# A change to a kernel

A Trainium2 kernel in Tile. Each change is traced through the code before it is run; then its result is given, and at the end why.

## The inputs

From the reference program:

~~~python
D_MODEL = 1024
BATCH = 1
SEQ = 256
DEPTH = 1
D_MIX = D_MODEL
D_A = D_MIX // 2
D_B = D_MIX - D_A
HEAD_CH = 64
N_HEADS_A = D_A // HEAD_CH
N_HEADS_B = D_B // HEAD_CH
CONV_A_WIDTH = 3
CONV_B_WIDTH = 31
D_IN = 3 * D_A + 2 * D_B
N_GROUPS = 4
EXPERTS_PER_GROUP = 8
N_EXPERTS = N_GROUPS * EXPERTS_PER_GROUP
TOP_K_IN_GROUP = 2
D_EXPERT = D_MODEL // 2
EPS = 1e-6
kernel_name = "hybrid_shortconv_conformer_hmoe_encoder"
_drawn_inputs = setup_inputs
def setup_inputs(seed: int = 0) -> dict:
    key = jax.random.key(seed)
    ks = jax.random.split(key, 20)
    f32 = jnp.float32
    nrm = lambda k, shape, scale: jax.random.normal(k, shape, f32) * scale
    L = DEPTH
    return {
        "x": jax.random.normal(ks[0], (BATCH, SEQ, D_MODEL), f32),
        "norm_mix_g": 1.0 + nrm(ks[1], (L, D_MODEL), 0.02),
        "w_in": nrm(ks[2], (L, D_MODEL, D_IN), D_MODEL ** -0.5),
        "conv_a_w": nrm(ks[3], (L, CONV_A_WIDTH, D_A), CONV_A_WIDTH ** -0.5),
        "conv_b_w": nrm(ks[4], (L, CONV_B_WIDTH, D_B), CONV_B_WIDTH ** -0.5),
        "conv_b_bias": nrm(ks[5], (L, D_B), 0.02),
        "ln_b_g": 1.0 + nrm(ks[6], (L, D_B), 0.02),
        "ln_b_b": nrm(ks[7], (L, D_B), 0.02),
        "beta_a": 1.0 + nrm(ks[8], (L, D_A), 0.02),
        "beta_b": 1.0 + nrm(ks[9], (L, D_B), 0.02),
        "w_out": nrm(ks[10], (L, D_MIX, D_MODEL), D_MIX ** -0.5),
        "norm_ffn_g": 1.0 + nrm(ks[11], (L, D_MODEL), 0.02),
        "w_route_group": nrm(ks[12], (L, D_MODEL, N_GROUPS), D_MODEL ** -0.5),
        "b_route_group": nrm(ks[13], (L, N_GROUPS), 0.01),
        "w_route_expert": nrm(ks[14], (L, D_MODEL, N_EXPERTS), D_MODEL ** -0.5),
        "b_route_expert": nrm(ks[15], (L, N_EXPERTS), 0.01),
        "w1": nrm(ks[16], (L, N_EXPERTS, D_MODEL, D_EXPERT), D_MODEL ** -0.5),
        "w3": nrm(ks[17], (L, N_EXPERTS, D_MODEL, D_EXPERT), D_MODEL ** -0.5),
        "w2": nrm(ks[18], (L, N_EXPERTS, D_EXPERT, D_MODEL), D_EXPERT ** -0.5),
        "norm_final_g": 1.0 + nrm(ks[19], (D_MODEL,), 0.02),
    }
def setup_inputs(seed=0):
    import zlib
    import numpy as np
    out = dict(_drawn_inputs(seed))
    spreads = {}
    factors = {'ln_b_g': 3.265,
     'ln_b_b': 3.61,
     'beta_a': 3.465,
     'beta_b': 3.23,
     'norm_ffn_g': 2.863,
     'b_route_group': 8.0,
     'b_route_expert': 4.232,
     'norm_final_g': 2.838}
    for name, (base, spread) in spreads.items():
        noise = np.random.default_rng([zlib.crc32(name.encode()), seed]).standard_normal(out[name].shape)
        drawn = base * np.exp(spread * noise) if base else spread * noise
        out[name] = __import__('jax').numpy.asarray(drawn.astype(out[name].dtype))
    for name, factor in factors.items():
        out[name] = (out[name] * factor).astype(out[name].dtype)
    return out
~~~

## The kernel

This version passes the check below. Lines that stand in the diff are not repeated here, as marked.

~~~python
from contextlib import ExitStack
import concourse.bass as bass
import concourse.tile as tile
from concourse import mybir
from concourse.bass import ds
# ... lines 6 to 11 stand in the diff
AF = mybir.ActivationFunctionType
OP = mybir.AluOpType
AX = mybir.AxisListType
PSUM = bass.MemoryType.PSUM
P = 128
T = 256
D = 1024
KD = D // P
CM = 512
NB = CM // P
E_ALL = 32
GRP = 4
EPG = E_ALL // GRP
F = 512
KF = F // P
CAP = 64
EPS = 1e-6
NEG = -1e30
BIG = 1024.0
RING = 20
WA, WB = 3, 31
HALO = (WB - 1) // 2
@with_exitstack
def encoder_kernel(ctx, tc, x, norm_mix_g, w_in, conv_a_w, conv_b_w, conv_b_bias, ln_b_g, ln_b_b,
                   beta_a, beta_b, w_out, norm_ffn_g, w_route_group, b_route_group,
                   w_route_expert, b_route_expert, w1, w3, w2, norm_final_g, out):
    nc = tc.nc
    PE, V, S, G = nc.tensor, nc.vector, nc.scalar, nc.gpsimd
    ring = ctx.enter_context(tc.tile_pool(name="ring", bufs=RING))
# ... lines 41 to 46 stand in the diff
    COL = {"i": 0, "b": 1, "c": 2, "v": 3, "g": 4}
    for name in "gvcib":
        c0 = COL[name] * CM
# ... lines 50 to 56 stand in the diff
    w2_v = w2[0].rearrange("e (p k) d -> e p k d", k=KF)
    for pr in range(E_ALL // 2):
        for nm, wv, hk in (("w1", w1_v, 4), ("w3", w3_v, 4), ("w2", w2_v, 2)):
            for h in range(2):
# ... lines 61 to 123 stand in the diff
    G.iota(ioe, pattern=[[1, E_ALL]], base=0, channel_multiplier=0, allow_small_or_imprecise_dtypes=True)
    gid = cst.tile([P, GRP, EPG], FT, name="gid")
    G.iota(gid, pattern=[[1, GRP], [0, EPG]], base=0, channel_multiplier=0,
           allow_small_or_imprecise_dtypes=True)
# ... lines 128 to 148 stand in the diff
        for k in range(KD):
            o = pt[k // 2][:, (k % 2) * T + h * P:(k % 2) * T + h * P + P]
            PE.matmul(o, xk[:, k], dg[:, h], start=True, stop=True)
    for k in range(KD):
        o = pt[k // 2][:, (k % 2) * T:(k % 2) * T + T]
        if k % 2:
# ... lines 155 to 357 stand in the diff
    iotab = iota
    def onehot(pr, sc):
        g = wk.tile([P, 2, 2 * CAP], FT, name="gt", bufs=3)
        for h in range(2):
            for e in range(2):
                n = 2 * pr + e
                V.tensor_scalar(g[:, h, e * CAP:(e + 1) * CAP], iotab, pm[:, h, n:n + 1], sc(h, n),
                                op0=OP.is_equal, op1=OP.mult)
        return g
    def gather(pr):
        g = onehot(pr, lambda h, n: r2[:, h:h + 1])
        xg = wk.tile([P, KD, 2 * CAP], FT, name="xg")
        for q in range(2):
            p = ps.tile([P, 4, P], FT, name="gp", tag="mm")
            for k in range(4):
                for h in range(2):
                    xk = x1[:, h].rearrange("p (d k) -> p k d", k=KD)
                    PE.matmul(p[:, k], xk[:, 4 * q + k], g[:, h], start=(h == 0), stop=(h == 1))
            V.tensor_tensor(xg[:, 4 * q:4 * q + 4], p,
                            g2[:, 4 * q:4 * q + 4, None].to_broadcast([P, 4, P]), op=OP.mult)
        return xg
    xgs = {0: gather(0)}
    w12 = cst.tile([P, 2, 2], FT, name="w12")
    pe_ = cst.tile([P, 2, GRP], FT, name="pe_")
    psel = cst.tile([P, 2], FT, name="psel")
    ngm = cst.tile([P, 2], FT, name="ngm")
    nem = cst.tile([P, 2], FT, name="nem")
    V.tensor_scalar(ngm, gm[:, :, 0], -1.0, None, op0=OP.mult)
    V.tensor_scalar(nem, em[:, :, 0], -1.0, None, op0=OP.mult)
    for h in range(2):
        S.activation(pe_[:, h], lg[:, h, 0:GRP], AF.Exp, bias=ngm[:, h:h + 1], accum_out=psel[:, h:h + 1])
        S.activation(w12[:, h], em[:, h, 0:2], AF.Exp, bias=nem[:, h:h + 1])
    wsum = cst.tile([P, 2], FT, name="wsum")
    V.tensor_tensor(wsum, w12[:, :, 0], w12[:, :, 1], op=OP.add)
    V.tensor_tensor(wsum, wsum, psel, op=OP.mult)
# ... lines 393 to 400 stand in the diff
    PE.matmul(cnt, ones_bf, mb[:, 1], start=False, stop=True)
    cmax = cst.tile([P, 1], FT, name="cmax")
    V.tensor_reduce(out=cmax, in_=cnt, axis=AX.X, op=OP.max)
    cint = cst.tile([P, 1], I32, name="cint")
    V.tensor_copy(cint, cmax)
    accm = acc_tiles()
    NP = E_ALL // 2
    def spread(pr):
        g = onehot(pr, lambda h, n: cw[:, h, n:n + 1])
        p = ps.tile([P, 2, P], FT, name="gwp", tag="mm")
        for h in range(2):
            PE.transpose(p[:, h], g[:, h], ident)
        gw = wk.tile([P, 2, P], FT, name="gw")
        S.copy(gw, p)
        return gw
    def hidden(pr):
        xg = xgs.pop(pr)
        hs = []
        for nm in ("w1", "w3"):
            p = ps.tile([P, F], FT, name="ph", tag="h")
            for k in range(KD):
                for e in range(2):
                    w = tiles[nm, 2 * pr + e, k // 4]
                    PE.matmul(p[e * CAP:(e + 1) * CAP], xg[:, k, e * CAP:(e + 1) * CAP], w[:, k % 4],
                              start=(k == 0), stop=(k == KD - 1))
            hs.append(p)
            if nm == "w1":
                sl = wk.tile([P, F], FT, name="sl", bufs=1)
                S.activation(sl, p, AF.Silu)
        a = wk.tile([P, F], FT, name="a")
        V.tensor_tensor(a, hs[1], sl, op=OP.mult)
        return a
    def turn(a):
        p = ps.tile([P, KF, P], FT, name="tp", tag="mm")
        ak = a.rearrange("p (f k) -> p k f", k=KF)
        for k in range(KF):
            PE.transpose(p[:, k], ak[:, k], ident)
        at = wk.tile([P, KF, P], FT, name="at")
        V.tensor_copy(at, p)
        return at
    def down(pr, at):
        ys = []
        for nh in range(2):
            p = ps.tile([P, 512], FT, name="yp", tag="mm")
            for k in range(KF):
                for e in range(2):
                    w = tiles["w2", 2 * pr + e, k // 2]
                    PE.matmul(p[e * CAP:(e + 1) * CAP], at[:, k, e * CAP:(e + 1) * CAP],
                              w[:, k % 2, nh * 512:(nh + 1) * 512], start=(k == 0), stop=(k == KF - 1))
            ysb = wk.tile([P, 512], FT, name="ysb", bufs=3)
            S.copy(ysb, p)
            ys.append(ysb)
        return ys
    def combine(pr, gw, ys):
        for h in range(2):
            for nh in range(2):
                PE.matmul(accm[h][nh], gw[:, h], ys[nh], start=(pr == 0), stop=(pr == NP - 1))
    def general():
        top = nc.values_load(cint[0:1, 0:1], min_val=0, max_val=T)
        with tc.If(top > CAP):
            cr = wk.tile([P, 2, E_ALL], FT, name="cr", bufs=1)
            V.tensor_scalar(cr, pm, float(CAP), None, op0=OP.is_ge)
            V.tensor_tensor(cr, cr, cw, op=OP.mult)
            cr2 = wk.tile([P, 2, E_ALL], FT, name="cr2", bufs=1)
            tT = ring.tile([P, KD, T], FT, name="tT", tag="wt")
            dg2 = wk.tile([P, 2, P], FT, name="dg2", bufs=1)
            for h in range(2):
                V.tensor_scalar(dg2[:, h], ident, r2[:, h:h + 1], None, op0=OP.mult)
                xk = x1[:, h].rearrange("p (d k) -> p k d", k=KD)
                for k in range(KD):
                    p = ps.tile([P, P], FT, name="ftp", tag="mm")
                    PE.matmul(p, xk[:, k], dg2[:, h], start=True, stop=True)
                    V.tensor_scalar(tT[:, k, h * P:(h + 1) * P], p, g2[:, k:k + 1], None, op0=OP.mult)
            with tc.For_i(0, E_ALL) as e:
                def fetch(wv, k, n):
                    ts = []
                    for h in range(2):
                        t = ring.tile([P, 2048], FT, name="ft", tag="wt")
                        tv = t.rearrange("p (a b) -> p a b", b=n)
                        nc.sync.dma_start(out=tv, in_=wv[ds(e, 1)][0][:, h * (k // 2):(h + 1) * (k // 2), :])
                        ts.append(tv)
                    return ts
                f1 = fetch(w1_v, KD, F)
                f3 = fetch(w3_v, KD, F)
                f2 = fetch(w2_v, KF, D)
                for h in range(2):
                    hs = []
                    for f in (f1, f3):
                        p = ps.tile([P, F], FT, name="fh", tag="h")
                        for k in range(KD):
                            PE.matmul(p, tT[:, k, h * P:(h + 1) * P], f[k // 4][:, k % 4],
                                      start=(k == 0), stop=(k == KD - 1))
                        hs.append(p)
                    sl = wk.tile([P, F], FT, name="sl", bufs=1)
                    S.activation(sl, hs[0], AF.Silu)
                    a = wk.tile([P, F], FT, name="a")
                    V.scalar_tensor_tensor(a, hs[1], cr[:, h, 0:1], sl, op0=OP.mult, op1=OP.mult)
                    at = turn(a)
                    for nh in range(2):
                        p = ps.tile([P, 512], FT, name="fy", tag="mm")
                        for k in range(KF):
                            PE.matmul(p, at[:, k], f2[k // 2][:, k % 2, nh * 512:(nh + 1) * 512],
                                      start=(k == 0), stop=(k == KF - 1))
                        sl_ = slice(nh * 512, (nh + 1) * 512)
                        V.tensor_tensor(x1[:, h, sl_], p, x1[:, h, sl_], op=OP.add)
                V.tensor_copy(cr2[:, :, 0:E_ALL - 1], cr[:, :, 1:E_ALL])
                V.tensor_copy(cr[:, :, 0:E_ALL - 1], cr2[:, :, 0:E_ALL - 1])
# ... lines 508 to 516 stand in the diff
            gfb = ring.tile([P, 2048], FT, name="gfb", tag="wt")[:, 0:D]
            for nh in range(2):
# ... lines 519 to 533 stand in the diff
        for nh in range(2):
            sl = slice(nh * 512, (nh + 1) * 512)
            V.tensor_tensor(x1[:, h, sl], accm[h][nh], x1[:, h, sl], op=OP.add)
        jk = wk.tile([P, KD, 2 * CAP], FT, name="xg")
        S.activation(jk.rearrange("p a b -> p (a b)"), x1[:, h], AF.Square, accum_out=ss[:, h:h + 1])
        S.activation(r2[:, h:h + 1], ss[:, h:h + 1], AF.Sqrt, bias=epst, scale=1.0 / D)
        V.reciprocal(r2[:, h:h + 1], r2[:, h:h + 1])
        V.scalar_tensor_tensor(x1[:, h], x1[:, h], r2[:, h:h + 1], gfb, op0=OP.mult, op1=OP.mult)
        nc.sync.dma_start(out=ov[:, h], in_=x1[:, h])
_INS = ["x", "norm_mix_g", "w_in", "conv_a_w", "conv_b_w", "conv_b_bias", "ln_b_g", "ln_b_b",
        "beta_a", "beta_b", "w_out", "norm_ffn_g", "w_route_group", "b_route_group",
        "w_route_expert", "b_route_expert", "w1", "w3", "w2", "norm_final_g"]
_OUTS = [((1, 256, 1024), "float32")]
def kernel(**inputs):
    import numpy as _np
    import concourse.bacc as _bacc
    import concourse.tile as _tile
    from concourse.bass_utils import run_bass_kernel_spmd as _run
    nc = _bacc.Bacc("TRN2", target_bir_lowering=False, num_devices=1)
    arrays, args = {}, []
    for name in _INS:
        a = _np.ascontiguousarray(inputs[name])
        arrays[f"in_{name}_dram"] = a
        args.append(nc.dram_tensor(f"in_{name}_dram", a.shape, mybir.dt.from_np(a.dtype), kind="ExternalInput").ap())
    for i, (shape, dtype) in enumerate(_OUTS):
        dt = mybir.dt.from_np(_np.dtype(dtype))
        args.append(nc.dram_tensor(f"out_{i}_dram", shape, dt, kind="ExternalOutput").ap())
    with _tile.TileContext(nc) as tc:
        encoder_kernel(tc, *args)
    r = _run(nc, [arrays], core_ids=[0])
    got = tuple(r.results[0][f"out_{i}_dram"] for i in range(len(_OUTS)))
    return got[0]
~~~

## The check

Each version is built for the chip and then run in the instruction-level simulator with its race detector on. The run must end, and the outputs must be finite and agree with the reference within bounds. A version can fail by a data race, a semaphore race, a deadlock, NaN or inf, wrong values, a read of memory that it has not written, or a refusal by the build. The simulator fills memory that was never written with NaN and refuses most reads of bytes that still belong to an earlier tile. Tile gives a tile its slot at its first write; tiles of one tag take their slots in the order in which the code first writes them, while other ready work may be reordered; a deadlock over slots is found when the kernel is built. The race detector takes semaphore waits and drains, with what follows from them, as order. Queue order serves between TensorE's matmuls and transposes, except in the row-tile case below; on another engine it does not order a compute instruction's write after an earlier compute instruction's read, whatever the distance. It also counts as data races, when nothing orders them, two engines on one PSUM bank and 32-partition quadrant, reads included; two matmuls from different row tiles of one tiling mode into one bank and quadrant; and two Pool instructions in which different Q7 cores both read or both write the same 16 partitions, the cores being counted from each operand's start partition. A wait on an engine's compute instruction covers its earlier compute instructions. Most reads of SBUF or PSUM bytes last written under another tensor's name are refused, padding included.

## Change 1, to the kernel above

~~~diff
--- before.py
+++ after.py
@@ -6,6 +6,7 @@
 from concourse.masks import make_identity
 from concourse._compat import with_exitstack
 FT = mybir.dt.float32
+FR = mybir.dt.float32r
 BF = mybir.dt.bfloat16
 I32 = mybir.dt.int32
 U32 = mybir.dt.uint32
@@ -41,6 +42,9 @@
     cst = ctx.enter_context(tc.tile_pool(name="cst", bufs=1))
     pacc = ctx.enter_context(tc.tile_pool(name="pacc", bufs=1, space=PSUM))
     ps = ctx.enter_context(tc.tile_pool(name="ps", bufs=2, space=PSUM))
+    mixctx = ExitStack()
+    mx = mixctx.enter_context(tc.tile_pool(name="mx", bufs=1))
+    mx2 = mixctx.enter_context(tc.tile_pool(name="mx2", bufs=2))
     ctx.enter_context(tc.manual_schedule())
     stream = []
     w_in_v = w_in[0].rearrange("(p k) c -> p k c", k=KD)
@@ -50,7 +54,7 @@
         for h in range(2):
             stream.append((("in", name, h), w_in_v[:, 4 * h:4 * h + 4, c0:c0 + CM]))
     w_out_v = w_out[0].rearrange("(b p) d -> p b d", p=P)
-    for j in (2, 3, 0, 1):
+    for j in range(4):
         stream.append((("out", j), w_out_v[:, 2 * j:2 * j + 2, :]))
     w1_v = w1[0].rearrange("e (p k) f -> e p k f", k=KD)
     w3_v = w3[0].rearrange("e (p k) f -> e p k f", k=KD)
@@ -61,63 +65,68 @@
                 for e in (2 * pr, 2 * pr + 1):
                     stream.append(((nm, e, h), wv[e][:, hk * h:hk * (h + 1), :]))
     tiles = {}
-    state = {"next": 0}
-    def load(n=1):
-        for _ in range(n):
-            i = state["next"]
-            if i >= len(stream):
-                return
-            key, src = stream[i]
-            t = ring.tile([P, 2048], FT, name="wt", tag="wt")
-            a = src.shape[1]
-            tv = t.rearrange("p (a b) -> p a b", a=a)
+    live = {"n": 0, "next": 0}
+    def slot(dt=FT, name="wt"):
+        live["n"] += 1
+        assert live["n"] <= RING
+        return ring.tile([P, 2048], dt, name=name, tag="wt")
+    def done(n):
+        live["n"] -= n
+    def fill(upto=None):
+        while live["n"] < RING and live["next"] < (len(stream) if upto is None else upto):
+            key, src = stream[live["next"]]
+            tv = slot().rearrange("p (a b) -> p a b", a=src.shape[1])
             nc.sync.dma_start(out=tv, in_=src)
             tiles[key] = tv
-            state["next"] += 1
+            live["next"] += 1
     x1 = cst.tile([P, 2, D], FT, name="x1")
     xv = x[0].rearrange("(h p) d -> p h d", p=P)
     nc.sync.dma_start(out=x1[:, 0], in_=xv[:, 0])
     nc.sync.dma_start(out=x1[:, 1], in_=xv[:, 1])
-    load(RING)
-    mixctx = ExitStack()
-    mx = mixctx.enter_context(tc.tile_pool(name="mx", bufs=1))
-    mx2 = mixctx.enter_context(tc.tile_pool(name="mx2", bufs=2))
+    fill(14)
     NPR = WB + WA + 5
     R_B, R_A, R_BIAS, R_LG, R_LB, R_BA, R_BB = 0, WB, WB + WA, WB + WA + 1, WB + WA + 2, WB + WA + 3, WB + WA + 4
-    prow = mx.tile([NPR, CM], FT, name="prow")
-    S.dma_start(out=prow[0:WB], in_=conv_b_w[0])
-    S.dma_start(out=prow[R_A:R_A + WA], in_=conv_a_w[0])
-    for r, a in ((R_BIAS, conv_b_bias), (R_LG, ln_b_g), (R_LB, ln_b_b), (R_BA, beta_a), (R_BB, beta_b)):
-        S.dma_start(out=prow[r:r + 1], in_=a)
-    g1 = cst.tile([P, KD], FT, name="g1")
-    S.dma_start(out=g1, in_=norm_mix_g.rearrange("o (p k) -> (o p) k", k=KD))
-    g2 = cst.tile([P, KD], FT, name="g2")
-    S.dma_start(out=g2, in_=norm_ffn_g.rearrange("o (p k) -> (o p) k", k=KD))
-    NR = GRP + E_ALL
-    wr = cst.tile([P, KD, NR], FT, name="wr")
-    S.dma_start(out=wr[:, :, 0:GRP], in_=w_route_group[0].rearrange("(p k) r -> p k r", k=KD))
-    S.dma_start(out=wr[:, :, GRP:NR], in_=w_route_expert[0].rearrange("(p k) r -> p k r", k=KD))
-    brow = cst.tile([1, NR], FT, name="brow")
-    S.dma_start(out=brow[:, 0:GRP], in_=b_route_group)
-    S.dma_start(out=brow[:, GRP:NR], in_=b_route_expert)
     ident = cst.tile([P, P], FT, name="ident")
     make_identity(nc, ident)
+    g1 = cst.tile([P, KD], FT, name="g1")
+    G.dma_start(out=g1, in_=norm_mix_g.rearrange("o (p k) -> (o p) k", k=KD))
+    prow = mx.tile([NPR, CM], FT, name="prow", tag="prow")
+    G.dma_start(out=prow[0:WB], in_=conv_b_w[0])
+    for r, a in ((R_BIAS, conv_b_bias), (R_LG, ln_b_g), (R_LB, ln_b_b), (R_BA, beta_a), (R_BB, beta_b)):
+        G.dma_start(out=prow[r:r + 1], in_=a)
+    G.dma_start(out=prow[R_A:R_A + WA], in_=conv_a_w[0])
+    g2 = cst.tile([P, KD], FT, name="g2")
+    G.dma_start(out=g2, in_=norm_ffn_g.rearrange("o (p k) -> (o p) k", k=KD))
+    g2r = mx.tile([KD, P], FT, name="g2r")
+    G.dma_start(out=g2r, in_=norm_ffn_g.rearrange("o (k p) -> (o k) p", k=KD))
+    NR = 8 + E_ALL
+    wr = cst.tile([P, KD, NR], FT, name="wr")
+    V.memset(wr[:, :, GRP:8], 0.0)
+    G.dma_start(out=wr[:, :, 0:GRP], in_=w_route_group[0].rearrange("(k p) r -> p k r", k=KD))
+    G.dma_start(out=wr[:, :, 8:NR], in_=w_route_expert[0].rearrange("(k p) r -> p k r", k=KD))
+    brow = cst.tile([1, NR], FT, name="brow")
+    V.memset(brow[:, GRP:8], NEG)
+    G.dma_start(out=brow[:, 0:GRP], in_=b_route_group)
+    G.dma_start(out=brow[:, 8:NR], in_=b_route_expert)
     epst = cst.tile([P, 1], FT, name="epst")
     V.memset(epst, EPS)
     onesd = cst.tile([P, P], FT, name="onesd")
     V.memset(onesd, 1.0 / CM)
-    headm = cst.tile([P, P], FT, name="headm")
-    V.memset(headm, 0.0)
+    hsel = cst.tile([P, 2], FT, name="hsel")
+    V.memset(hsel, 0.0)
     for a in range(2):
-        V.memset(headm[64 * a:64 * a + 64, 64 * a:64 * a + 64], 1.0 / 64.0)
+        V.memset(hsel[64 * a:64 * a + 64, a:a + 1], 1.0 / 64.0)
     onerow = cst.tile([1, P], FT, name="onerow")
     V.memset(onerow, 1.0)
+    ones_bf = cst.tile([P, P], BF, name="ones_bf")
+    V.memset(ones_bf, 1.0)
+    ub = mx.tile([P, NB, T + 2 * HALO], FT, name="ub", tag="ub")
+    V.memset(ub[:, :, 0:HALO], 0.0)
+    V.memset(ub[:, :, T + HALO:], 0.0)
     tri = cst.tile([P, P], BF, name="tri")
     G.memset(tri, 1.0)
     G.affine_select(out=tri, in_=tri, compare_op=OP.is_gt, fill=0.0, base=0,
                     pattern=[[1, P]], channel_multiplier=-1)
-    ones_bf = cst.tile([P, P], BF, name="ones_bf")
-    V.memset(ones_bf, 1.0)
     iota = cst.tile([P, CAP], FT, name="iota")
     G.iota(iota, pattern=[[1, CAP]], base=0, channel_multiplier=0, allow_small_or_imprecise_dtypes=True)
     ioe = cst.tile([P, E_ALL], FT, name="ioe")
@@ -128,21 +137,18 @@
     def acc_tiles():
         return [[pacc.tile([P, 512], FT, name=f"acc{a}{b}", tag=f"acc{a}{b}") for b in range(2)]
                 for a in range(2)]
+    hT = mx.tile([P, KD, T], FT, name="hT", tag="hT")
+    junk = hT.rearrange("p k t -> p (k t)")
     ss = cst.tile([P, 2], FT, name="ss")
     r1 = cst.tile([P, 2], FT, name="r1")
-    dg = mx.tile([P, 2, P], FT, name="dg")
-    hT = mx.tile([P, KD, T], FT, name="hT", tag="hT")
+    dg = mx2.tile([P, 2, P], FT, name="dg", tag="sg")
+    S.activation(junk[:, 0:D], x1[:, 0], AF.Square, accum_out=ss[:, 0:1])
+    V.scalar_tensor_tensor(junk[:, D:], x1[:, 1], 1.0, x1[:, 1], op0=OP.mult, op1=OP.mult,
+                           accum_out=ss[:, 1:2])
     for h in range(2):
-        S.activation(hT.rearrange("p k t -> p (k t)")[:, h * D:(h + 1) * D], x1[:, h], AF.Square,
-                     accum_out=ss[:, h:h + 1])
         S.activation(r1[:, h:h + 1], ss[:, h:h + 1], AF.Sqrt, bias=epst, scale=1.0 / D)
         V.reciprocal(r1[:, h:h + 1], r1[:, h:h + 1])
         V.tensor_scalar(dg[:, h], ident, r1[:, h:h + 1], None, op0=OP.mult)
-    prm = cst.tile([P, NB, NPR], FT, name="prm")
-    pp = ps.tile([P, NB, NPR], FT, name="pp", tag="mm")
-    for b in range(NB):
-        PE.transpose(pp[:, b, :], prow[:, b * P:(b + 1) * P], ident[:NPR, :NPR])
-    S.copy(prm, pp)
     pt = [t for row in acc_tiles() for t in row]
     for h in range(2):
         xk = x1[:, h].rearrange("p (d k) -> p k d", k=KD)
@@ -155,203 +161,287 @@
             S.mul(hT[:, k], o, g1[:, k:k + 1])
         else:
             V.tensor_scalar(hT[:, k], o, g1[:, k:k + 1], None, op0=OP.mult)
+    prm = cst.tile([P, NB, NPR], FT, name="prm")
+    pp = ps.tile([P, NB, NPR], FT, name="pp", tag="mm")
+    for b in range(NB):
+        PE.transpose(pp[:, b, :], prow[:, b * P:(b + 1) * P], ident[:NPR, :NPR])
+    V.tensor_copy(prm, pp)
+    xhi = slot(FR, "xhi").rearrange("p (k t) -> p k t", k=KD)
+    xlo = slot(FR, "xlo").rearrange("p (k t) -> p k t", k=KD)
+    hi = {}
+    def split_x():
+        S.copy(xhi, hT)
+        G.tensor_tensor(xlo, hT, xhi.bitcast(FT), op=OP.subtract)
+    def split_w(key):
+        w = tiles[key]
+        h_ = slot(FR, "whi").rearrange("p (a b) -> p a b", a=w.shape[1])
+        S.copy(h_, w)
+        hi[key] = h_
+    def split_lo(key, eng):
+        w = tiles[key]
+        eng.tensor_tensor(w.bitcast(FR), w, hi[key].bitcast(FT), op=OP.subtract)
+    NPJ = [0]
+    def pj_tile():
+        NPJ[0] += 1
+        return ps.tile([P, T], FT, name="pj", tag=("h", "mm")[NPJ[0] % 2])
     def proj(name, b):
-        p = ps.tile([P, T], FT, name="pj", tag="h")
+        p = pj_tile()
+        bs = slice(b * P, (b + 1) * P)
+        if ("in", name, 0) not in hi:
+            for k in range(KD):
+                w = tiles["in", name, k // 4]
+                PE.matmul(p, w[:, k % 4, bs], hT[:, k], start=(k == 0), stop=(k == KD - 1))
+            return p
         for k in range(KD):
-            w = tiles["in", name, k // 4]
-            PE.matmul(p, w[:, k % 4, b * P:(b + 1) * P], hT[:, k], start=(k == 0), stop=(k == KD - 1))
+            w = hi["in", name, k // 4][:, k % 4, bs]
+            PE.matmul(p, w, xhi[:, k], start=(k == 0), stop=False)
+            PE.matmul(p, w, xlo[:, k], start=False, stop=False)
+        for k in range(KD):
+            w = tiles["in", name, k // 4].bitcast(FR)[:, k % 4, bs]
+            PE.matmul(p, w, xhi[:, k], start=False, stop=(k == KD - 1))
         return p
-    ub = mx.tile([P, NB, T + 2 * HALO], FT, name="ub")
-    G.memset(ub[:, :, 0:HALO], 0.0)
-    G.memset(ub[:, :, T + HALO:], 0.0)
     y = mx.tile([P, 2 * NB, T], FT, name="y")
     vb = y[:, NB:, :]
+    cacc = acc_tiles()[0]
+    ready = [False] * NB
     def conv_b():
         for b in range(NB):
+            a = cacc[b // 2][:, (b % 2) * T:(b % 2) * T + T]
             w = lambda j: prm[:, b, R_B + j:R_B + j + 1]
             while not ready[b]:
                 yield False
-            V.tensor_scalar(vb[:, b], ub[:, b, 0:T], w(0), prm[:, b, R_BIAS:R_BIAS + 1],
+            V.tensor_scalar(a, ub[:, b, 0:T], w(0), prm[:, b, R_BIAS:R_BIAS + 1],
                             op0=OP.mult, op1=OP.add)
             yield True
             for j in range(1, WB):
-                V.scalar_tensor_tensor(vb[:, b], ub[:, b, j:j + T], w(j), vb[:, b], op0=OP.mult, op1=OP.add)
+                V.scalar_tensor_tensor(vb[:, b] if j == WB - 1 else a, ub[:, b, j:j + T], w(j), a,
+                                       op0=OP.mult, op1=OP.add)
                 yield True
-    ready = [False] * NB
     taps = conv_b()
     def run_taps(n):
         for _ in range(n):
             if next(taps, False) is False:
                 return
-    sgs = {}
-    def gate(b):
+    def gate_val(b):
         p = proj("g", b)
         sg = mx2.tile([P, T], FT, name="sg")
         S.activation(sg, p, AF.Sigmoid)
-        sgs[b] = sg
-    def val(b):
         p = proj("v", b)
-        V.tensor_tensor(ub[:, b, HALO:HALO + T], p, sgs.pop(b), op=OP.mult)
+        V.tensor_tensor(ub[:, b, HALO:HALO + T], p, sg, op=OP.mult)
         ready[b] = True
-    for b2 in range(2):
-        gate(2 * b2)
-        run_taps(12)
-        gate(2 * b2 + 1)
-        run_taps(12)
-        val(2 * b2)
-        run_taps(12)
-        val(2 * b2 + 1)
-        run_taps(10)
-    load(4)
-    def head_stats(blk):
-        sq = mx2.tile([P, T], FT, name="sq")
-        S.activation(sq, y[:, blk], AF.Square)
-        p = ps.tile([P, T], FT, name="hs", tag="mm")
-        PE.matmul(p, headm, sq, start=True, stop=True)
-        return p
-    def head_scale(blk, p, row):
-        rt = mx2.tile([P, T], FT, name="rt")
-        S.activation(rt, p, AF.Sqrt, bias=epst)
-        V.reciprocal(rt, rt)
-        b = blk % NB
-        V.scalar_tensor_tensor(y[:, blk], y[:, blk], prm[:, b, row:row + 1], rt, op0=OP.mult, op1=OP.mult)
-    def a_block(b):
-        p = proj("c", b)
-        ca = mx2.tile([P, T], FT, name="ca", tag="sg")
-        S.copy(ca, p)
-        run_taps(8)
+    gate_val(0)
+    run_taps(17)
+    split_x()
+    gate_val(1)
+    run_taps(17)
+    split_w(("in", "c", 0))
+    split_lo(("in", "c", 0), G)
+    split_w(("in", "c", 1))
+    split_lo(("in", "c", 1), G)
+    gate_val(2)
+    run_taps(17)
+    gate_val(3)
+    done(4)
+    run_taps(200)
+    ca = mx.tile([P, NB, T], FT, name="ca", tag="hT")
+    def tmp():
+        return mx2.tile([P, T], FT, name="tmp", bufs=3)
+    def a_mid(b):
         p = proj("i", b)
+        ai = tmp()
+        S.copy(ai, p)
         ua = mx2.tile([P, T + 2], FT, name="ua")
         G.memset(ua[:, 0:1], 0.0)
         G.memset(ua[:, T + 1:], 0.0)
-        V.tensor_tensor(ua[:, 1:T + 1], p, ca, op=OP.mult)
-        w = lambda j: prm[:, b, R_A + j:R_A + j + 1]
-        V.tensor_scalar(y[:, b], ua[:, 0:T], w(0), None, op0=OP.mult)
-        for j in (1, 2):
-            V.scalar_tensor_tensor(y[:, b], ua[:, j:j + T], w(j), y[:, b], op0=OP.mult, op1=OP.add)
-        run_taps(8)
+        G.tensor_tensor(ua[:, 1:T + 1], ai, ca[:, b], op=OP.mult)
+        ts = []
+        for j in range(WA):
+            t = y[:, b] if j == 0 else tmp()
+            S.mul(t, ua[:, j:j + T], prm[:, b, R_A + j:R_A + j + 1])
+            if j:
+                G.tensor_tensor(y[:, b], y[:, b], t, op=OP.add)
+    def a_out(b):
         p = proj("b", b)
-        V.tensor_tensor(y[:, b], p, y[:, b], op=OP.mult)
-        run_taps(8)
-    def ln_b():
-        mu = ps.tile([P, T], FT, name="mu", tag="mm")
-        for b in range(NB):
-            PE.matmul(mu, onesd, vb[:, b], start=(b == 0), stop=(b == NB - 1))
-        for b in range(NB):
-            V.tensor_tensor(vb[:, b], vb[:, b], mu, op=OP.subtract)
-        va = ps.tile([P, T], FT, name="va", tag="mm")
+        t = tmp()
+        S.copy(t, p)
+        G.tensor_tensor(y[:, b], y[:, b], t, op=OP.mult)
+    split_w(("in", "i", 0))
+    split_lo(("in", "i", 0), G)
+    split_w(("in", "i", 1))
+    split_lo(("in", "i", 1), G)
+    fill()
+    for b in range(NB):
+        p = proj("c", b)
+        S.copy(ca[:, b], p)
+    done(4)
+    split_w(("in", "b", 0))
+    split_lo(("in", "b", 0), G)
+    split_w(("in", "b", 1))
+    split_lo(("in", "b", 1), G)
+    fill()
+    for b in range(NB):
+        a_mid(b)
+    done(4)
+    for j in range(2):
+        split_w(("out", j))
+        split_lo(("out", j), G)
+    fill()
+    for b in range(NB):
+        a_out(b)
+    done(6)
+    for j in range(2, 4):
+        split_w(("out", j))
+        split_lo(("out", j), G)
+    def head_stats(g0, eng):
+        p = ps.tile([P, 2, 8], FT, name="hs", tag="mm")
         for b in range(NB):
             sq = mx2.tile([P, T], FT, name="sq")
-            S.activation(sq, vb[:, b], AF.Square)
-            PE.matmul(va, onesd, sq, start=(b == 0), stop=(b == NB - 1))
-        rt = mx2.tile([P, T], FT, name="rt")
-        S.activation(rt, va, AF.Sqrt, bias=epst)
-        V.reciprocal(rt, rt)
-        for b in range(NB):
-            V.tensor_tensor(vb[:, b], vb[:, b], rt, op=OP.mult)
-            S.activation(vb[:, b], vb[:, b], AF.Silu, bias=prm[:, b, R_LB:R_LB + 1],
-                         scale=prm[:, b, R_LG:R_LG + 1])
-    a_block(0)
-    a_block(1)
-    a_block(2)
-    while next(taps, False):
-        pass
-    pc = proj("c", 3)
-    ca3 = mx2.tile([P, T], FT, name="ca", tag="sg")
-    S.copy(ca3, pc)
-    ln_b()
-    pi = proj("i", 3)
-    ua = mx2.tile([P, T + 2], FT, name="ua")
-    G.memset(ua[:, 0:1], 0.0)
-    G.memset(ua[:, T + 1:], 0.0)
-    V.tensor_tensor(ua[:, 1:T + 1], pi, ca3, op=OP.mult)
-    w = lambda j: prm[:, 3, R_A + j:R_A + j + 1]
-    V.tensor_scalar(y[:, 3], ua[:, 0:T], w(0), None, op0=OP.mult)
-    for j in (1, 2):
-        V.scalar_tensor_tensor(y[:, 3], ua[:, j:j + T], w(j), y[:, 3], op0=OP.mult, op1=OP.add)
-    pb = proj("b", 3)
-    V.tensor_tensor(y[:, 3], pb, y[:, 3], op=OP.mult)
-    load(6)
-    for blk in (4, 5, 6, 7, 0, 1, 2, 3):
-        head_scale(blk, head_stats(blk), R_BB if blk >= NB else R_BA)
+            S.activation(sq, y[:, g0 + b], AF.Square)
+            for h in range(2):
+                PE.matmul(p[:, h, 2 * b:2 * b + 2], sq[:, h * P:(h + 1) * P], hsel, start=True, stop=True)
+        rs = mx2.tile([P, 2, 8], FT, name="rs")
+        S.activation(rs, p, AF.Sqrt, bias=epst)
+        V.reciprocal(rs, rs)
+        rx = mx.tile([P, 2, 8, 64], FT, name="rx", tag="ub")
+        eng.tensor_copy(rx, rs[:, :, :, None].to_broadcast([P, 2, 8, 64]))
+        return rx
+    yhi = slot(FR, "yhi").rearrange("p (b t) -> p b t", b=2 * NB)
+    fill()
+    def head_scale(g0, rs, row):
+        for b2 in range(2):
+            p = ps.tile([P, 2, T], FT, name="hb", tag="h")
+            for b in range(2):
+                for h in range(2):
+                    c = 2 * (2 * b2 + b)
+                    PE.transpose(p[:, b, h * P:(h + 1) * P],
+                                 rs[:, h, c:c + 2].rearrange("p a b -> p (a b)"), ident)
+            for b in range(2):
+                n = 2 * b2 + b
+                yb = y[:, g0 + n]
+                V.scalar_tensor_tensor(yb, yb, prm[:, n, row:row + 1], p[:, b], op0=OP.mult, op1=OP.mult)
+                S.copy(yhi[:, g0 + n], yb)
+                V.tensor_tensor(yb.bitcast(FR), yb, yhi[:, g0 + n].bitcast(FT), op=OP.subtract)
     accs = acc_tiles()
-    first, last = (4, 5, 6, 7), (0, 1, 2, 3)
     def oproj(blk, h, nh, st, sp):
-        w = tiles["out", blk // 2]
-        PE.matmul(accs[h][nh], y[:, blk, h * P:(h + 1) * P], w[:, blk % 2, nh * 512:(nh + 1) * 512],
-                  start=st, stop=sp)
-    for blk in first:
+        o = accs[h][nh]
+        ts_ = slice(h * P, (h + 1) * P)
+        cs = slice(nh * 512, (nh + 1) * 512)
+        wh = hi["out", blk // 2][:, blk % 2, cs]
+        wl = tiles["out", blk // 2].bitcast(FR)[:, blk % 2, cs]
+        PE.matmul(o, yhi[:, blk, ts_], wh, start=st, stop=False)
+        PE.matmul(o, yhi[:, blk, ts_], wl, start=False, stop=False)
+        PE.matmul(o, y[:, blk, ts_].bitcast(FR), wh, start=False, stop=sp)
+    def oproj_a(blk):
         for h in range(2):
             for nh in range(2):
-                oproj(blk, h, nh, blk == first[0], False)
-    V.tensor_tensor(wr, wr, g2[:, :, None].to_broadcast([P, KD, NR]), op=OP.mult)
+                oproj(blk, h, nh, blk == 0, False)
+    mu = ps.tile([P, T], FT, name="mu", tag="mm")
+    for b in range(NB):
+        PE.matmul(mu, onesd, vb[:, b], start=(b == 0), stop=(b == NB - 1))
+    V.tensor_tensor(vb, vb, mu[:, None, :].to_broadcast([P, NB, T]), op=OP.subtract)
+    rsa = head_stats(0, G)
+    va = ps.tile([P, 2], FT, name="va", tag="mm")
+    sqs = ca
+    for b in range(NB):
+        S.activation(sqs[:, b], vb[:, b], AF.Square)
+    for h in range(2):
+        for b in range(NB):
+            PE.matmul(va[:, h:h + 1], sqs[:, b, h * P:(h + 1) * P], onesd[:, 0:1], start=(b == 0), stop=(b == NB - 1))
+    rv = mx2.tile([P, 2], FT, name="rv")
+    S.activation(rv, va, AF.Sqrt, bias=epst)
+    V.reciprocal(rv, rv)
+    prv = ps.tile([P, T], FT, name="prv", tag="mm")
+    for h in range(2):
+        PE.transpose(prv[:, h * P:(h + 1) * P], rv[:, h:h + 1].to_broadcast([P, P]), ident)
+    for b in range(NB):
+        V.tensor_tensor(vb[:, b], vb[:, b], prv, op=OP.mult)
+        S.activation(vb[:, b], vb[:, b], AF.Silu, bias=prm[:, b, R_LB:R_LB + 1],
+                     scale=prm[:, b, R_LG:R_LG + 1])
+    head_scale(0, rsa, R_BA)
+    oproj_a(0)
+    oproj_a(1)
+    rsb = head_stats(NB, V)
+    oproj_a(2)
+    oproj_a(3)
+    done(4)
+    head_scale(NB, rsb, R_BB)
+    fill()
+    pg = ps.tile([P, KD], FT, name="pg", tag="mm")
+    PE.transpose(pg, g2r, ident[:KD, :KD])
+    V.tensor_tensor(wr, wr, pg[:, :, None].to_broadcast([P, KD, NR]), op=OP.mult)
     bb = cst.tile([P, NR], FT, name="bb")
     pbb = ps.tile([P, NR], FT, name="pbb", tag="mm")
     PE.matmul(pbb, onerow, brow, start=True, stop=True)
     S.copy(bb, pbb)
     r2 = cst.tile([P, 2], FT, name="r2")
+    s4 = cst.tile([P, 2, 2], FT, name="s4")
     xT = mx.tile([P, KD, T], FT, name="xT", tag="hT")
     lg = cst.tile([P, 2, NR], FT, name="lg")
-    for h in range(2):
-        for blk in last:
-            for nh in range(2):
-                oproj(blk, h, nh, False, blk == last[-1])
-        for nh in range(2):
-            sl = slice(nh * 512, (nh + 1) * 512)
-            V.tensor_tensor(x1[:, h, sl], accs[h][nh], x1[:, h, sl], op=OP.add)
-        S.activation(ub.rearrange("p b t -> p (b t)")[:, 0:D], x1[:, h], AF.Square, accum_out=ss[:, h:h + 1])
+    def residual(h, nh):
+        sl = slice(nh * 512, (nh + 1) * 512)
+        V.tensor_tensor(x1[:, h, sl], accs[h][nh], x1[:, h, sl], op=OP.add)
+        jk = mx.tile([P, 512], FT, name="jk1", tag="prow")
+        S.activation(jk, x1[:, h, sl], AF.Square,
+                     accum_out=s4[:, h, nh:nh + 1])
+    def logits(h, nh):
+        p = ps.tile([P, 4, P], FT, name="xtp", tag="h")
+        for k in range(4):
+            PE.transpose(p[:, k], x1[:, h, (4 * nh + k) * P:(4 * nh + k + 1) * P], ident)
+        hs = slice(h * P, (h + 1) * P)
+        V.tensor_copy(xT[:, 4 * nh:4 * nh + 4, hs], p)
+        if nh == 0:
+            pls[h] = ps.tile([P, NR], FT, name="pl", tag="mm")
+        for k in range(4 * nh, 4 * nh + 4):
+            PE.matmul(pls[h], xT[:, k, hs], wr[:, k], start=(k == 0), stop=(k == KD - 1))
+    def finish(h):
+        V.tensor_tensor(ss[:, h:h + 1], s4[:, h, 0:1], s4[:, h, 1:2], op=OP.add)
         S.activation(r2[:, h:h + 1], ss[:, h:h + 1], AF.Sqrt, bias=epst, scale=1.0 / D)
         V.reciprocal(r2[:, h:h + 1], r2[:, h:h + 1])
-    load(4)
-    for h in range(2):
-        xk = x1[:, h].rearrange("p (d k) -> p k d", k=KD)
-        for q in range(2):
-            p = ps.tile([P, 4, P], FT, name="xtp", tag="h")
-            for k in range(4):
-                PE.transpose(p[:, k], xk[:, 4 * q + k], ident)
-            if q:
-                S.copy(xT[:, 4 * q:4 * q + 4, h * P:(h + 1) * P], p)
-            else:
-                V.tensor_copy(xT[:, 4 * q:4 * q + 4, h * P:(h + 1) * P], p)
-        pl = ps.tile([P, NR], FT, name="pl", tag="mm")
-        for k in range(KD):
-            PE.matmul(pl, xT[:, k, h * P:(h + 1) * P], wr[:, k], start=(k == 0), stop=(k == KD - 1))
-        V.scalar_tensor_tensor(lg[:, h], pl, r2[:, h:h + 1], bb, op0=OP.mult, op1=OP.add)
-    gl = cst.tile([P, 2, 8], FT, name="gl")
-    V.memset(gl, NEG)
-    V.tensor_copy(gl[:, :, 0:GRP], lg[:, :, 0:GRP])
+        V.scalar_tensor_tensor(lg[:, h], pls[h], r2[:, h:h + 1], bb, op0=OP.mult, op1=OP.add)
+    pls = {}
+    for h, nh in ((0, 0), (0, 1), (1, 0), (1, 1)):
+        for blk in range(NB, 2 * NB):
+            oproj(blk, h, nh, False, blk == 2 * NB - 1)
+        residual(h, nh)
+        if (h, nh) == (0, 1):
+            logits(0, 0)
+        if (h, nh) == (1, 0):
+            logits(0, 1)
+            finish(0)
+        if (h, nh) == (1, 1):
+            logits(1, 0)
+    done(5)
+    logits(1, 1)
+    finish(1)
+    fill()
     gm = cst.tile([P, 2, 8], FT, name="gm")
     gi = cst.tile([P, 2, 8], U32, name="gi")
-    for h in range(2):
-        V.max(gm[:, h], gl[:, h])
-        V.max_index(gi[:, h], gm[:, h], gl[:, h])
     gf = cst.tile([P, 2], FT, name="gf")
-    V.tensor_copy(gf, gi[:, :, 0])
     le = cst.tile([P, 2, E_ALL], FT, name="le")
     gidf = gid.rearrange("p a b -> p (a b)")
-    for h in range(2):
-        V.tensor_scalar(le[:, h], gidf, gf[:, h:h + 1], NEG, op0=OP.not_equal, op1=OP.mult)
-    V.tensor_tensor(le, le, lg[:, :, GRP:NR], op=OP.add)
     em = cst.tile([P, 2, 8], FT, name="em")
     ei = cst.tile([P, 2, 8], U32, name="ei")
+    ef = cst.tile([P, 2, 2], FT, name="ef")
+    m1 = cst.tile([P, 2, E_ALL], FT, name="m1")
+    m2 = cst.tile([P, 2, E_ALL], FT, name="m2")
+    mb = cst.tile([P, 2, E_ALL], BF, name="mb")
+    pm = cst.tile([P, 2, E_ALL], FT, name="pm")
     for h in range(2):
+        V.max(gm[:, h], lg[:, h, 0:8])
+        V.max_index(gi[:, h], gm[:, h], lg[:, h, 0:8])
+        V.tensor_copy(gf[:, h:h + 1], gi[:, h, 0:1])
+        V.tensor_scalar(le[:, h], gidf, gf[:, h:h + 1], NEG, op0=OP.not_equal, op1=OP.mult)
+        V.tensor_tensor(le[:, h], le[:, h], lg[:, h, 8:NR], op=OP.add)
         V.max(em[:, h], le[:, h])
         V.max_index(ei[:, h], em[:, h], le[:, h])
-    ef = cst.tile([P, 2, 2], FT, name="ef")
-    V.tensor_copy(ef, ei[:, :, 0:2])
-    m1 = cst.tile([P, 2, E_ALL], FT, name="m1")
-    m2 = cst.tile([P, 2, E_ALL], FT, name="m2")
-    ioeb = ioe[:, None, :].to_broadcast([P, 2, E_ALL])
-    V.tensor_tensor(m1, ioeb, ef[:, :, 0:1].to_broadcast([P, 2, E_ALL]), op=OP.is_equal)
-    V.tensor_tensor(m2, ioeb, ef[:, :, 1:2].to_broadcast([P, 2, E_ALL]), op=OP.is_equal)
-    mb = cst.tile([P, 2, E_ALL], BF, name="mb")
-    V.tensor_tensor(mb, m1, m2, op=OP.add)
+        V.tensor_copy(ef[:, h], ei[:, h, 0:2])
+        V.tensor_scalar(m1[:, h], ioe, ef[:, h, 0:1], None, op0=OP.is_equal)
+        V.scalar_tensor_tensor(mb[:, h], ioe, ef[:, h, 1:2], m1[:, h], op0=OP.is_equal, op1=OP.add)
+        V.tensor_scalar(pm[:, h], mb[:, h], -BIG, BIG, op0=OP.mult, op1=OP.add)
     pos = ps.tile([P, 2, E_ALL], FT, name="pos", tag="mm")
     PE.matmul(pos[:, 0], tri, mb[:, 0], start=True, stop=True)
     PE.matmul(pos[:, 1], ones_bf, mb[:, 0], start=True, stop=False)
     PE.matmul(pos[:, 1], tri, mb[:, 1], start=False, stop=True)
-    pm = cst.tile([P, 2, E_ALL], FT, name="pm")
-    V.tensor_scalar(pm, mb, -BIG, BIG, op0=OP.mult, op1=OP.add)
     V.tensor_tensor(pm, pos, pm, op=OP.add)
     mixctx.close()
     wk = ctx.enter_context(tc.tile_pool(name="wk", bufs=2))
@@ -393,8 +483,9 @@
     V.reciprocal(wsum, wsum)
     cw = cst.tile([P, 2, E_ALL], FT, name="cw")
     V.tensor_tensor(w12, w12, wsum[:, :, None].to_broadcast([P, 2, 2]), op=OP.mult)
+    V.tensor_tensor(m2, mb, m1, op=OP.subtract)
+    V.tensor_tensor(m2, m2, w12[:, :, 1:2].to_broadcast([P, 2, E_ALL]), op=OP.mult)
     V.tensor_tensor(m1, m1, w12[:, :, 0:1].to_broadcast([P, 2, E_ALL]), op=OP.mult)
-    V.tensor_tensor(m2, m2, w12[:, :, 1:2].to_broadcast([P, 2, E_ALL]), op=OP.mult)
     V.tensor_tensor(cw, m1, m2, op=OP.add)
     cnt = ps.tile([P, E_ALL], FT, name="cnt", tag="mm")
     PE.matmul(cnt, ones_bf, mb[:, 0], start=True, stop=False)
@@ -508,9 +599,16 @@
     prev = None
     for pr in range(NP):
         a = hidden(pr)
-        load(8)
+        done(8)
+        fill()
+        if prev is not None:
+            combine(*prev)
+        gw = spread(pr)
+        at = turn(a)
         if pr + 1 < NP:
             xgs[pr + 1] = gather(pr + 1)
+        if pr == NP - 2:
+            general()
         if pr == NP - 1:
             gfrow = ring.tile([P, 2048], FT, name="gfrow", tag="wt")[0:1, 0:D]
             S.dma_start(out=gfrow, in_=norm_final_g.rearrange("(o d) -> o d", o=1))
@@ -519,15 +617,10 @@
                 p = ps.tile([P, 512], FT, name="gfp", tag="mm")
                 PE.matmul(p, onerow, gfrow[:, nh * 512:(nh + 1) * 512], start=True, stop=True)
                 S.copy(gfb[:, nh * 512:(nh + 1) * 512], p)
-        gw = spread(pr)
-        at = turn(a)
-        if prev is not None:
-            combine(*prev)
         ys = down(pr, at)
-        load(4)
+        done(4)
+        fill()
         prev = (pr, gw, ys)
-        if pr == NP - 2:
-            general()
     combine(*prev)
     ov = out[0].rearrange("(h p) d -> p h d", p=P)
     for h in range(2):
~~~

### Trace

Step 1. The hunks in order.
- `FR` is added as float32r.
- `mx` and `mx2` move before `manual_schedule`. The `out` tiles now stream in order 0 to 3.
- `load` becomes `slot`/`done`/`fill` with the Python counter `live` on tag "wt". Small loads move to the Pool queue. `wr` and `brow` widen to 40 columns, and `headm` becomes `hsel`.
- The norm prologue shares `hT` as `junk`. `dg` goes to tag "sg", and `prm` moves later.
- Projections use hi/lo float32r splits in ring slots. The taps accumulate in PSUM tags acc00 and acc01. Path A moves to ScalarE and Pool. Head statistics, output projection, residual, logits and routing are rewritten.
- `m2` is derived from `mb - m1`.
- In the expert loop, `combine`, `spread` and `turn` come earlier, and `general()` moves from after `down` and the reload to before `down`.

Step 2. Ring count through the mixer. `fill(14)` gives 14 live; `xhi` and `xlo` give 16; the two c splits give 18. `done(4)` for g and v leaves 14. The i splits give 16 and `fill()` brings 20. After the c projections `done(4)` leaves 16; the b splits give 18, and two fills give 20. `done(4)` for i leaves 16; `out` 0 and 1 give 18, and fill gives 20. `done(6)` covers four b tiles plus `xhi` and `xlo`, leaving 14. `out` 2 and 3 give 16, `yhi` 17, fill 20. `done(4)` and `fill()` return to 20, and `done(5)` and `fill()` do so again. Every `done` follows the readers it counts, and `assert live["n"] <= RING` holds throughout. Loaded entries are 14+4+2+2+3+4+5 = 34, and live entries are 14 to 33.

Step 3. Could mixer space overflow? `mx` holds prow 2048, g2r 512, hT 8192, ub 4576 and y 8192 bytes, 23520 in all; `rx` at 4096 fits inside tag "ub". `mx2` holds sg 2048, sq 2048, ua 2064, tmp 3072 and about 192 for `rs` and `rv`, 9424. The `cst` tiles, padded to 32 bytes, come to about 15552. The ring is 163840. The total is 212336 against about 208 KiB. It fits, narrowly, and `wk` at 31232 replaces the mixer pools later.

Step 4. Are new operands legal? The Trainium skill's PSUM page says GpSimd cannot touch PSUM. Pool reads `hT`, `xhi`, the weight tiles `w` and `hi[key]`, `ai`, `ca`, `y`, `t` and `rs`, all SBUF; `S.copy(ai, p)` and `S.copy(t, p)` evacuate first. `V.tensor_tensor(wr, wr, pg...)` has one PSUM input, and `V.scalar_tensor_tensor(a, ub..., w(j), a, ...)` also has one. The float32r matmuls read operands written through FR views: `xhi`, `xlo`, `h_`, `w.bitcast(FR)`, `yhi` and `yb.bitcast(FR)`. Each multiplies FR by FR.

Step 5. Is anything read unwritten? Columns 4 to 7 of `wr` and `brow` come from the memsets with 0 and NEG, so `V.max(gm[:, h], lg[:, h, 0:8])` sees NEG padding. `s4` is filled in `residual` for both halves before `finish`. `hsel` is memset whole before its two blocks. The halos of `ub` are memset and its middle is written by `gate_val`. `ca` takes the `hT` slot after `split_x` and all g and v projections, its last readers. These close.

Step 6. Do the arithmetic layouts agree? `x1` is transposed by contiguous 128-column chunks, and `wr` loads as `(k p)`, with `g2r` as `(k p)` transposed to [p, k]; they match. The `hT` path keeps `(d k)` with `w_in` as `(p k)`. hi·hi, hi·lo and lo·hi are summed, so values stay close to fp32. The head transposes map `rs[:, h, c:c+2]`, [128, 2·64], to channels by tokens, which is the layout of `y`. In `hs` and `va`, each group finishes before the next `start=True`, so cleared bits do no harm. Each `accs` bank carries one group.

Step 7. The PSUM tags: "mm" and "h" have two banks each, plus four accumulators, eight in all. `pls[0]` stays in "mm" until `finish(0)`, while `pls[1]` is made afterwards; `xtp` uses "h". No third "mm" tile is needed in between.

Step 8. The expert loop, first trip. At pr=0 live is 14 to 33. `hidden(0)` reads eight, `done(8)` and `fill()` load 34 to 41; `down(0)` then reads the w2 four, `done(4)` and `fill()` load 42 to 45. A middle trip, pr=7, behaves alike. The stream has 14 + 16·12 = 206 entries. After pr=13, 34 + 14·12 = 202 are loaded, and live is 182 to 201.

Step 9. The trip pr=14. Pair 14 is 182 to 193 and pair 15 is 194 to 205. `hidden(14)` reads 182 to 189, and `done(8)` leaves 190 to 201; `fill()` loads the last four, 202 to 205. Sixteen slots are held: four w2 tiles of pair 14 and twelve tiles of pair 15. Four are free.

Step 10. Now `if pr == NP - 2: general()` runs before `ys = down(pr, at)`. It asks the same tag for `tT = ring.tile(..., tag="wt")` and six `ft` tiles through `fetch`, two each for f1, f3 and f2. These use `ring.tile` directly, so the assertion in `slot` does not see them. Does 16 + 7 fit in 20? It does not. `tT`, both f1 tiles and the first f3 tile fill the ring; the second f3 tile finds no slot.

Step 11. Can a slot come free there? `tT` is read in every iteration. f1 and f3 are read in both `h` trips, after all six fetches in the body. Pair 14's w2 is read by `down(14)`, and pair 15 by `hidden(15)` and `down(15)`, all after the If. The If is scheduled as a unit that outside instructions cannot enter, and the loop sits inside it, so `down(14)` cannot be taken in the middle. The fetch waits for releases that lie behind it.

Step 12. In the earlier version `general()` followed `down(14)`, with pair 14 wholly read: twelve held plus seven is 19 of 20. The old placement fitted; the move alone breaks it. Whether `top > CAP` holds at run time does not matter, since slots are assigned for the block when the kernel is built.

Step 13. A secondary look: `at` of pair 14 also stays live across `general()`, where `turn` takes "at" tiles from two slots. One remains, and whether this alone is fatal is left open.

Step 14. Weighing. Space, operand legality, first writes and values close on the printed lines. The ring shortage is certain on every schedule: 23 tiles against `RING = 20`, with the missing releases after the block that waits. The forecast is a deadlock over "wt" slots, found during the build at the second f3 fetch in `general()`.

Verdict before the run: it deadlocks (chance of passing: 4 in 100).

### Result

The version deadlocked.

~~~text
DeadlockException: Deadlock detected!
Tile tT_3198 (needed by I-3193, BassTileConditionalBlock from kernel.py::551) is waiting for a slot of tag 'wt' of pool 'ring' (bufs=20); only 16 of that tag's slots are held (by wt_2993, wt_2995, wt_2997, wt_2999, wt_3001, wt_3003, wt_3005, wt_3007, wt_3078, wt_3080, wt_3082, wt_3084, wt_3124, wt_3126, wt_3128, wt_3130), but this control-flow block can't start until as many are free as its body uses.
If the tiles on a line above must be live at the same time, raise bufs= for their tag or give some of them another tag.
  line 654, in kernel: with _tile.TileContext(nc) as tc:
~~~

## Trying a fix

Steps 9 to 12 found this: the block holding `tT_3198` needs seven `wt` slots before it starts, and the 16 held leave four of `bufs=20`. The repair must release pair 14's four w2 tiles first, so `general()` belongs after `down(pr, at)`.

~~~diff
--- before.py
+++ after.py
@@ -608,6 +608,4 @@
         if pr + 1 < NP:
             xgs[pr + 1] = gather(pr + 1)
-        if pr == NP - 2:
-            general()
         if pr == NP - 1:
             gfrow = ring.tile([P, 2048], FT, name="gfrow", tag="wt")[0:1, 0:D]
@@ -622,4 +620,6 @@
         fill()
         prev = (pr, gw, ys)
+        if pr == NP - 2:
+            general()
     combine(*prev)
     ov = out[0].rearrange("(h p) d -> p h d", p=P)
~~~

After `down(14)` only pair 15's twelve tiles are held, and `fill()` has nothing left to load, so 12 + 7 = 19 of 20 slots suffice. `gather(15)` still reads `x1` before the block changes it, and `gw` and `ys` stay live as in the passing version. The remaining risk is a race or wrong value in the rewritten mixer, which the build failure would have hidden; the trace found none there. Chance of passing: 85 in 100.

The patched version was refused by the build.

~~~text
DOES NOT COMPILE: [INTERNAL_ERROR] [NCC_INLA001] Unhandled exception with message: === BIR verification failed ===
Reason: Instruction output is consumed by FP32r matmult I-459 but is not rounded to FP32r
Instruction: I-87
Opcode: DMACopy
Instruction Source: (DMACopy: I-87)Source Kernel "kernel:"File "kernel.py",line 79
Output index: 0
Argument AP:
Access Pattern: [[2048,128],[512,4],[1,512]]
Offset: 0
Memory Location: {wt_86}@SB<0,147584>(128x8192)#Internal DebugInfo: <wt_86||[128, 2048]>
[cut]
~~~

### A second try, on top of the first

The first fault is gone: the build gets past `general()` and shows another that it hid. The verifier says DMACopy I-87, through `{wt_86}`, writes memory that FP32r matmul I-459 consumes, without rounding. `fill` loads that tile as plain FT, then change 1's `split_lo` stores the low part back into it through `w.bitcast(FR)`, and `proj` multiplies it as FR. The overwrite is complete, so the refusal likely goes by tile: every writer of a tile read as FP32r must round. `oproj` repeats the slip with tiles `"out"` and with `y`, which FT operations write before `yb.bitcast(FR)`. The low parts need tiles of their own. Space is narrow, so ring slots serve: each `wlo` replaces its spent FT tile by `done(1)`, and `ylo` replaces one prefetched tile, making `done(5)` into `done(6)`. The text is cut after the `Memory Location` line.

~~~diff
--- before.py
+++ after.py
@@ -170,4 +170,5 @@
     xlo = slot(FR, "xlo").rearrange("p (k t) -> p k t", k=KD)
     hi = {}
+    lo = {}
     def split_x():
         S.copy(xhi, hT)
@@ -180,5 +181,8 @@
     def split_lo(key, eng):
         w = tiles[key]
-        eng.tensor_tensor(w.bitcast(FR), w, hi[key].bitcast(FT), op=OP.subtract)
+        l_ = slot(FR, "wlo").rearrange("p (a b) -> p a b", a=w.shape[1])
+        eng.tensor_tensor(l_, w, hi[key].bitcast(FT), op=OP.subtract)
+        lo[key] = l_
+        done(1)
     NPJ = [0]
     def pj_tile():
@@ -198,5 +202,5 @@
             PE.matmul(p, w, xlo[:, k], start=False, stop=False)
         for k in range(KD):
-            w = tiles["in", name, k // 4].bitcast(FR)[:, k % 4, bs]
+            w = lo["in", name, k // 4][:, k % 4, bs]
             PE.matmul(p, w, xhi[:, k], start=False, stop=(k == KD - 1))
         return p
@@ -307,4 +311,5 @@
         return rx
     yhi = slot(FR, "yhi").rearrange("p (b t) -> p b t", b=2 * NB)
+    ylo = slot(FR, "ylo").rearrange("p (b t) -> p b t", b=2 * NB)
     fill()
     def head_scale(g0, rs, row):
@@ -321,5 +326,5 @@
                 V.scalar_tensor_tensor(yb, yb, prm[:, n, row:row + 1], p[:, b], op0=OP.mult, op1=OP.mult)
                 S.copy(yhi[:, g0 + n], yb)
-                V.tensor_tensor(yb.bitcast(FR), yb, yhi[:, g0 + n].bitcast(FT), op=OP.subtract)
+                V.tensor_tensor(ylo[:, g0 + n], yb, yhi[:, g0 + n].bitcast(FT), op=OP.subtract)
     accs = acc_tiles()
     def oproj(blk, h, nh, st, sp):
@@ -328,8 +333,8 @@
         cs = slice(nh * 512, (nh + 1) * 512)
         wh = hi["out", blk // 2][:, blk % 2, cs]
-        wl = tiles["out", blk // 2].bitcast(FR)[:, blk % 2, cs]
+        wl = lo["out", blk // 2][:, blk % 2, cs]
         PE.matmul(o, yhi[:, blk, ts_], wh, start=st, stop=False)
         PE.matmul(o, yhi[:, blk, ts_], wl, start=False, stop=False)
-        PE.matmul(o, y[:, blk, ts_].bitcast(FR), wh, start=False, stop=sp)
+        PE.matmul(o, ylo[:, blk, ts_], wh, start=False, stop=sp)
     def oproj_a(blk):
         for h in range(2):
@@ -411,5 +416,5 @@
         if (h, nh) == (1, 1):
             logits(1, 0)
-    done(5)
+    done(6)
     logits(1, 1)
     finish(1)
~~~

Every float32r operand now lies in a tile that only FR outputs write, so the named refusal should go. The splits peak at 19 live slots; `yhi` and `ylo` make 18 before a fill to 20, and `done(6)` restores the old prefetch position of 34 entries. No pool grows. The risk is another verifier rule, or a value or race fault not yet reached, since no version of this mixer has run. Chance of passing: 77 in 100.

The patched version passed the check.

The run confirms both repairs together; it was not made on a chip. The move alone had already ended the deadlock. The first try credits steps 9 to 12 with the rule that the block needs its seven slots before it starts; those steps give only the count, and the rule comes from the message. The risk named in that try also left out a refusal of an operand by the build, which is what came. That a tile is refused by any unrounded writer stays an inference, and the `y` part was not tested apart from the `"in"` and `"out"` parts. The patch cures both faults for the check. It gives up the earlier place of `general()`, the in-place low parts, and one prefetched tile until `done(6)`.

## Why change 1 failed

Two rules decide the case. For the slots, the control-flow block here starts only when as many `wt` slots are free as its body uses, and releases behind the block cannot help. This comes from the first message. The starting kernel's order, with `down` ahead of `general()`, protected the same body.

For the operands, the build asks that what an FP32r matmul consumes be rounded by its producer. The refusal named the load although `split_lo` overwrites the whole tile with an FR output before `proj` reads it, so a rounded rewrite in place did not satisfy it. Separate `wlo` and `ylo` tiles, written only through FR outputs, passed. Before the change, the projections and the output projection multiplied plain FT tiles, so this rule had nothing to refuse.

On a chip. The build stops while the instructions are being ordered, so no program exists and nothing reaches a chip.

The trace in hindsight. The verdict was right: steps 9 and 12, with the sum of 16 and 7 in step 10, decided the deadlock.

Step 10 is false in "`tT`, both f1 tiles and the first f3 tile fill the ring": `tT` itself waits, because the whole block needs its seven slots before it starts. Step 14 repeats this with "at the second f3 fetch in `general()`", and step 11 with "The fetch waits".

Step 4 lists the FR views that write the operands but leaves out the FT writers of the same tiles, the load in `fill` among them. Step 14's claim that "operand legality" closes is therefore false: the build refused this mixer once the deadlock was gone.

Step 3 gives "ua 2064"; with 32-byte padding it is 2 × 1056 = 2112, so the total is 212384, still under about 208 KiB.

Step 13's doubt about "at" is not settled by the runs; in the patched version `down(14)` has already read that tile.

To carry over. When a call containing a control-flow block moves ahead of the last readers of a shared tag, add the slots held at the new place by tiles outside the block to the slots of that tag that the block's body uses, one for each of its tiles but at most `bufs`, whether or not they are live together, and compare with `bufs`. Tiles taken directly from the pool escape a hand-written counter such as `live`. For a tile that a float32r matmul reads, list all its writers, loads included; where one of them is a plain load like the one in `fill`, which does not round, one cure is to give the rounded value a tile of its own.
